# A change to a kernel

A Trainium2 kernel in raw Bass. Each change is traced through the code before it is run; then its result is given, and at the end why.

## The inputs

From the reference program:

~~~python
D_MODEL = 2048
BATCH = 1
SEQ = 256
DEPTH = 2
DEC_BATCH = 8
DEC_SEQ = 4
PAST_LEN = 2048
PAGE_SIZE = 128
N_MIXERS = 2
HEAD_SIZE = 64
N_HEADS = D_MODEL // HEAD_SIZE
DECAY_LORA = max(32, int(round(D_MODEL ** 0.5 * 1.8 / 32)) * 32)
AAA_LORA = max(32, int(round(D_MODEL ** 0.5 * 1.8 / 32)) * 32)
MV_LORA = max(32, int(round(D_MODEL ** 0.5 * 1.3 / 32)) * 32)
GATE_LORA = max(32, int(round(D_MODEL ** 0.8 * 0.6 / 32)) * 32)
GN_EPS = 64e-5
LN_EPS = 1e-5
POOL_WINDOWS = (2, 4, 8, 16)
POOL_GROUPS = len(POOL_WINDOWS)
POOL_GROUP_WIDTH = D_MODEL // POOL_GROUPS
POOL_BUF = max(POOL_WINDOWS) - 1
D_FF = int(math.ceil(8 * D_MODEL / 3 / 256)) * 256
ALPHA = (2 * DEPTH) ** 0.25
BETA = (8 * DEPTH) ** -0.25
N_RWKV = (DEPTH + N_MIXERS - 1) // N_MIXERS
N_POOL = DEPTH // N_MIXERS
kernel_name = "rwkv7_pool_interleaved_deepnorm_step"
_drawn_inputs = setup_inputs
def setup_inputs(seed: int = 0) -> dict:
    key = jax.random.key(seed)
    ks = iter(jax.random.split(key, 40))
    nrm = lambda shape, s: jax.random.normal(next(ks), shape, jnp.float32) * s
    D, H, N = D_MODEL, N_HEADS, HEAD_SIZE
    G, W = POOL_GROUPS, POOL_GROUP_WIDTH
    nv = max(N_RWKV - 1, 1)
    return {
        "x_prompt": nrm((BATCH, SEQ, D), 1.0),
        "x_sample": nrm((DEC_BATCH, DEC_SEQ, D), 1.0),
        "state_wkv": nrm((N_RWKV, DEC_BATCH, H, N, N), 0.3),
        "state_shift": nrm((N_RWKV, DEC_BATCH, D), 1.0),
        "state_pool": nrm((N_POOL, DEC_BATCH, POOL_BUF, D), 1.0),
        "ln_g": 1.0 + nrm((DEPTH, 2, D), 0.05),
        "ln_b": nrm((DEPTH, 2, D), 0.02),
        "rw_mu": jax.random.uniform(next(ks), (N_RWKV, 6, D), jnp.float32),
        "rw_wr": nrm((N_RWKV, D, D), D ** -0.5),
        "rw_wk": nrm((N_RWKV, D, D), D ** -0.5),
        "rw_wv": nrm((N_RWKV, D, D), D ** -0.5),
        "rw_wo": nrm((N_RWKV, D, D), D ** -0.5 * BETA),
        "rw_w0": jax.random.uniform(next(ks), (N_RWKV, D), jnp.float32, -3.0, 1.0),
        "rw_w1": nrm((N_RWKV, D, DECAY_LORA), D ** -0.5),
        "rw_w2": nrm((N_RWKV, DECAY_LORA, D), 0.1 * DECAY_LORA ** -0.5),
        "rw_a0": nrm((N_RWKV, D), 0.1),
        "rw_a1": nrm((N_RWKV, D, AAA_LORA), D ** -0.5),
        "rw_a2": nrm((N_RWKV, AAA_LORA, D), 0.3 * AAA_LORA ** -0.5),
        "rw_v0": nrm((nv, D), 0.1),
        "rw_v1": nrm((nv, D, MV_LORA), D ** -0.5),
        "rw_v2": nrm((nv, MV_LORA, D), 0.3 * MV_LORA ** -0.5),
        "rw_g1": nrm((N_RWKV, D, GATE_LORA), D ** -0.5),
        "rw_g2": nrm((N_RWKV, GATE_LORA, D), GATE_LORA ** -0.5),
        "rw_kk": 0.85 + nrm((N_RWKV, D), 0.05),
        "rw_ka": 1.0 + nrm((N_RWKV, D), 0.05),
        "rw_rk": nrm((N_RWKV, H, N), 0.1),
        "rw_gn_g": 1.0 + nrm((N_RWKV, D), 0.05),
        "rw_gn_b": nrm((N_RWKV, D), 0.02),
        "pool_w": nrm((N_POOL, G, W, W), W ** -0.5 * BETA),
        "pool_scale": 1.0 + nrm((N_POOL, D), 0.1),
        "ffn_w_in": nrm((DEPTH, D, 2 * D_FF), D ** -0.5),
        "ffn_w_down": nrm((DEPTH, D_FF, D), D_FF ** -0.5 * BETA),
    }
def setup_inputs(seed=0):
    import zlib
    import numpy as np
    out = dict(_drawn_inputs(seed))
    spreads = {}
    factors = {'rw_w1': 5.821, 'rw_w2': 5.273, 'rw_kk': 12.206, 'rw_gn_g': 5.953, 'rw_gn_b': 21.806}
    for name, (base, spread) in spreads.items():
        noise = np.random.default_rng([zlib.crc32(name.encode()), seed]).standard_normal(out[name].shape)
        drawn = base * np.exp(spread * noise) if base else spread * noise
        out[name] = jnp.asarray(drawn.astype(out[name].dtype))
    for name, factor in factors.items():
        out[name] = (out[name] * factor).astype(out[name].dtype)
    return out
~~~

## The kernel

This version passes the check below. Parts that the changes do not touch are left out, as marked.

~~~python
from contextlib import ExitStack
import numpy as np
import concourse.bass as bass
from concourse import mybir
F32 = mybir.dt.float32
F32R = mybir.dt.float32r
ACT = mybir.ActivationFunctionType
ALU = mybir.AluOpType
D = 2048
SEQ = 256
NSEQ, NSTEP = 8, 4
NS = NSEQ * NSTEP
T = SEQ + NS
# ... lines 14 to 16 left out
P = 128
KC = D // P
FC = FF // P
HG = FC // 2
# ... lines 21 to 23 left out
BUF = 15
ALPHA = 4.0 ** 0.25
# ... lines 26 to 28 left out
CH = 64
SLAB = dict(first=4, ffn0=24, pool=176, ffn1=180)
OUT = dict(first=0, o=20, ffn0=36, pool=156, ffn1=172)
FFN_SLABS, FFN_OUTS = 76, 60
# ... lines 33 to 36 left out
BESIDE = {1: "w", 2: "w", 3: "w", 4: "w", 5: "a", 6: "a", 7: "a", 8: "a", 9: "g", 10: "g", 11: "g", 12: "g", 14: "k",
# ... lines 38 to 45 left out
MU_ROW = dict(r=0, w=1, k=2, v=3, a=4, g=5)
PCOL = dict(w0=96, a0=112, k_k=128, k_a=144, r_k=160, gn_g=176, gn_b=192, scale=208, ln_g=256, ln_b=320)
def shape_constants():
# ... lines 49 to 52 left out
    perm = np.concatenate([c.astype(np.float32) for c in cols], 1)
# ... lines 54 to 59 left out
    notstart = np.ones(T)
    notstart[0:SEQ:CH] = 0
    notstart[SEQ::NSTEP] = 0
    half = lambda m: np.tile(m, (2, 1))
    ci, cj = np.arange(CH)[:, None], np.arange(CH)[None, :]
    wkv = [same & (i < j), same & (i <= j), half(ci < cj)] + [half(level(CH, m)) for m in (2, 4, 8, 16, 32)]
    wkv += [half(level(CH, 1).T), half(np.eye(CH))]
    wkv += [np.tile(s4 & up, (4, 1)), np.tile(s4 & upi, (4, 1)), np.tile(level(NS, 1).T, (4, 1)),
            np.tile(level(NS, 2), (4, 1)), np.tile(np.eye(NS), (4, 1)),
            np.tile(t4[:, None] // NSTEP == np.arange(NSEQ)[None, :], (4, 1)), np.tile(notstart, (P, 1))]
    wkv = np.concatenate([c.astype(np.float32) for c in wkv], 1)
    inv = np.ones((4, 16), np.float32)
# ... lines 72 to 78 stand in the diff
        self.eng, self.sem, self.per, self.i, self.n = eng, sem, per, 0, 0
    def turn(self, i):
        assert self.per == 0 or self.n in (0, self.per), self.n
        self.i, self.n = i, 0
    def __call__(self, ins):
        self.n += 1
        ins.then_inc(self.sem, 1)
        self.eng.wait_ge(self.sem, self.i * self.per + self.n)
def build(nc, x_prompt, x_sample, state_wkv, state_shift, state_pool, ln_g, ln_b, rw_mu, rw_wr, rw_wk, rw_wv,
          rw_wo, rw_w0, rw_w1, rw_w2, rw_a0, rw_a1, rw_a2, rw_g1, rw_g2, rw_kk, rw_ka, rw_rk, rw_gn_g, rw_gn_b,
          pool_w, pool_scale, ffn_w_in, ffn_w_down, c_perm, c_wkv, c_inv,
          y_prompt, y_sample, wkv_p, shift_p, pool_p, wkv_s, shift_s, pool_s):
    ctx = ExitStack()
    with ctx:
        base = (nc.sbuf_base + 31) // 32 * 32
        place = {}
        def at(name, shape, dt, offset):
            n = 4
            for s in shape[1:]:
                n *= s
            place[name] = (offset, offset + n)
            return nc.alloc_sbuf_tensor_at(name, shape, dt, offset=base + offset)
        def after(name):
            return place[name][1]
        def sem(name):
            return ctx.enter_context(nc.semaphore(name))
        RAW = at("RAW", [P, 4, 2048], F32, 0)
        WH = at("WH", [P, 2, 2048], F32R, after("RAW"))
        WL = at("WL", [P, 2, 2048], F32R, after("WH"))
        X = at("X", [P, KC, T + 1], F32, after("WL"))
        XPS = at("XPS", [P, KC, NS], F32, after("X"))
        PAR = at("PAR", [P, 3 * P], F32, after("XPS"))
        OMU = at("OMU", [P, 96], F32, after("PAR"))
        CP = at("CP", [P, 4 * P], F32, after("OMU"))
        TM = at("TM", [P, 2, T], F32, after("CP"))
        LHH = at("LHH", [P, 4, T], F32R, after("TM"))
        LHL = at("LHL", [P, 4, T], F32R, after("LHH"))
        MH = [None, None]
        ML = [None, None]
        MH[0] = at("MH0", [P, KC, T], F32R, after("LHL"))
        ML[0] = at("ML0", [P, KC, T], F32R, after("MH0"))
        MH[1] = at("MH1", [P, KC, T], F32R, after("ML0"))
        ML[1] = at("ML1", [P, KC, T], F32R, after("MH1"))
        R = at("R", [P, KC, T], F32, after("ML1"))
# ... lines 123 to 166 left out
        for b in range(2):
            z = Tiles()
            t = {n: ring(f"{n}_{b}", shape) for n, shape in TILES.items()}
            t |= {n: at(f"{n}_{b}", shape, F32, place[f"{o}_{b}"][0]) for n, (o, shape) in SHARED.items()}
# ... lines 171 to 177 left out
            pairs.append(z)
        hid = place["MH1"][0]
        HH = at("HH", [P, HG, T], F32R, hid)
        HL = at("HL", [P, HG, T], F32R, after("HH"))
        assert after("HL") <= after("XX")
# ... lines 183 to 197 stand in the diff
        SUM = at("SUM", [P, T], F32, place["LHH"][0])
        IDN = CP[:, 0:P]
        AVG = CP[:, P:2 * P]
        HEADS = CP[:, 2 * P:3 * P]
        HEADAVG = CP[:, 3 * P:4 * P]
# ... lines 203 to 225 left out
        def par(name, c):
            return PAR[:, bass.ds(PCOL[name] + c, 1)]
# ... lines 228 to 242 left out
        row_ready = sem("row_ready")
        out_free = sem("out_free")
# ... lines 245 to 267 left out
        hl_ready = sem("hl_ready")
# ... lines 269 to 351 left out
        def evicted(n):
            kind, at = OUTPUTS[n]
            return {"gate": (yg_ready, at + 1), "early": (early_ready, at + 1),
                    "late": (out_free, 4 + OUT["o"] + at + 1)}[kind]
        OUTPUTS = [("gate", c) for c in range(12)] + [("early", m) for m in range(KC)] + [("gate", c) for c in range(12, 16)]
# ... lines 357 to 363 stand in the diff
        @block.sync
        def _(sp):
            sp.dma_start(CP[:, :], c_perm).then_inc(const_in, 16)
            for b in range(4):
                cols = slice(b * 512, (b + 1) * 512)
                sp.dma_start(XROW[:, b, 0:2, :], x_prompt[0][:, cols].rearrange("(a p) n -> p a n", p=P))\
                  .then_inc(xrow_in[b], 16)
                sp.dma_start(XROW[0:NS, b, 2, :], x_sample.rearrange("b t d -> (b t) d")[:, cols])\
                  .then_inc(xrow_in[b], 16)
                sp.dma_start(XROW[NS:NS + NSEQ, b, 2, :], state_shift[0][:, cols]).then_inc(xrow_in[b], 16)
# ... lines 374 to 376 left out
            for n, name in enumerate(FIRST):
# ... lines 378 to 385 left out
                if n == 3:
                    sp.wait_ge(x_ready, KC)
                    sp.dma_start(XKEEP, X[:, :, 1:T + 1]).then_inc(xkept, 16)
# ... lines 389 to 403 left out
            sp.wait_ge(slab_used, 2 + SLAB["ffn0"])
# ... lines 405 to 438 left out
                                 RAW[:, j, 0:HH2 * P].rearrange("p (k m) -> p k m", k=HH2),
                                 w_down[r0:r0 + HH2 * P, bass.ds((2 * i + j // 2) * P, P)]
                                 .rearrange("(k p) m -> p k m", p=P))
            ffn(0)
            for j in range(4):
# ... lines 444 to 450 stand in the diff
            pool.sem_inc(x_bank_free, 6)
            for j in range(4):
                pool.sem_inc(raw_landed[j], 16)
            pool.sem_inc(hi_ready, SLAB["first"])
            pool.sem_inc(lo_ready, SLAB["first"] + 4)
            pool.sem_inc(slab_used, SLAB["first"] + 2)
            pool.sem_inc(out_free, 4)
            pool.sem_inc(hl_ready, 2)
            pool.sem_inc(pc_lo, 3)
            pool.sem_inc(pc_used, 3)
            for z in pairs:
                for steps in (z.pe, z.dve, z.act, z.npe, z.ndve, z.nact, z.dpe, z.ddve, z.dact):
                    pool.sem_inc(steps.sem, steps.n)
                pool.sem_inc(z.store_done, 1)
# ... lines 465 to 473 left out
            pool.dma_start(shift_p[0], x_prompt[0, SEQ - 1:SEQ, :]).then_inc(stores, 16)
            pool.dma_start(shift_s[0], x_sample[:, NSTEP - 1, :]).then_inc(stores, 16)
            pool.dma_start(pool_s[0][:, 0:BUF - NSTEP, :], state_pool[0][:, NSTEP:BUF, :]).then_inc(stores, 16)
# ... lines 477 to 483 left out
            def results(z, i, more):
# ... lines 485 to 502 left out
                pool.sem_inc(z.store_done, 1)
            pool.wait_ge(slab_used, 2 + SLAB["ffn0"])
# ... lines 505 to 507 left out
            states(pairs[1], 0)
            with pool.Fori(0, KC // 2 - 1) as i:
                for z in pairs:
                    results(z, i, True)
            for z in pairs:
                results(z, KC // 2 - 1, False)
# ... lines 514 to 520 stand in the diff
                        if k:
# ... lines 522 to 555 stand in the diff
                pool.dma_start(y_prompt[0].rearrange("(a p) d -> p a d", p=P)[:, :, cs], YROW[:, 0:2, cs])\
                    .then_inc(final_stores, 16)
                pool.dma_start(y_sample.rearrange("b t d -> (b t) d")[:, cs], YROW[0:NS, 2, cs])\
                    .then_inc(final_stores, 16)
            pool.wait_ge(final_stores, 16 * 8)
        @block.tensor
        def _(pe):
# ... lines 563 to 568 left out
            def take_bank(o):
                pe.wait_ge(out_free, o + 1)
# ... lines 571 to 623 left out
            def pair(z, p, i, part, done):
# ... lines 625 to 636 left out
                if part == DENSE:
                    def ready(steps, step, turn=0):
# ... lines 639 to 857 left out
            pe.wait_ge(out_free, 4 + len(FIRST))
            weave("D" * PHASES[DENSE], pair, (0, 0, DENSE))
            pe.wait_ge(wkv_const, 16)
            def units():
# ... lines 862 to 868 left out
                for e, (kind, m, a) in enumerate(UNITS):
# ... lines 870 to 889 left out
                    for k in range(4):
                        ins = three(bank[n % 2][:, 0:T], PH[slot][:, k * P:(k + 1) * P], PL[slot][:, k * P:(k + 1) * P],
                                    MH[0][:, k0 + k, :], ML[0][:, k0 + k, :], first and k == 0, last and k == 3)
                    ins.then_inc(pc_used, 1)
                    if last:
                        n += 1
                    yield
            out = units()
            turns("pe", pair, out)
# ... lines 899 to 906 stand in the diff
                        ins = pe.matmul(PS[5][:, 0:T], AVG, SQ[:, c, :], start=c == 0, stop=c == KC - 1)
                ins.then_inc(ln["var"], 1)
            def ffn(layer, lnk):
                for g in range(2):
                    s0 = SLAB[f"ffn{layer}"] + g * FFN_SLABS
                    o0 = OUT[f"ffn{layer}"] + g * FFN_OUTS
                    def up(j, k):
                        return three(PS[j][:, 0:T], WH[:, j % 2, k * P:(k + 1) * P], WL[:, j % 2, k * P:(k + 1) * P],
                                     MH[0][:, k, :], ML[0][:, k, :], k == 0, k == KC - 1)
# ... lines 916 to 921 left out
                    if g == 0:
                        take_slab(s0 + 1)
                        take_bank(o0 + 1)
                        for k in range(KC):
                            pe.wait_ge(ln["lo"], HALVED[lnk] + k + 1)
# ... lines 927 to 938 left out
                    def outputs(i, js):
                        for j in js:
                            c = 4 * i + j // 2
                            take_slab(s1 + 8 * i + j)
                            if j % 2 == 0:
                                take_bank(o1 + c)
                            for k in range(HH2):
                                kk = (j % 2) * HH2 + k
                                if kk == HG - 1 and isinstance(i, int):
                                    pe.wait_ge(hl_ready, hidden_before + HG)
                                ins = three(PS[j // 2][:, 0:T], WH[:, j % 2, k * P:(k + 1) * P],
                                            WL[:, j % 2, k * P:(k + 1) * P], HH[:, kk, :], HL[:, kk, :],
                                            kk == 0, kk == HG - 1)
                            ins.then_inc(slab_used, 1)
                    outputs(0, range(8))
                    with pe.Fori(1, KC // 4) as i:
                        outputs(i, range(8))
# ... lines 956 to 977 stand in the diff
                take_slab(SLAB["pool"] + j)
                for m in range(4):
                    o = OUT["pool"] + 4 * j + m
                    take_bank(o)
                    for k in range(4):
                        c = k * 512 + m * P
                        ins = three(PS[m][:, 0:T], WH[:, j % 2, c:c + P], WL[:, j % 2, c:c + P],
# ... lines 985 to 990 stand in the diff
            for q in range(4):
                pe.wait_ge(ln["done"], 3 * KC + 4 * q + 4)
                for a, n in enumerate((P, P, NS)):
                    z = 3 * q + a
                    if z >= 2:
                        pe.wait_ge(yrow_ready, z - 1)
                    for c in range(4):
                        ins = pe.transpose(PS[6 + z % 2][0:n, c * P:(c + 1) * P],
                                           X[:, 4 * q + c, 1 + a * P:1 + a * P + n], IDN)
                    ins.then_inc(yt["T"], 1)
        @block.scalar
        def _(act):
            def hi(q, j, s, n=2048, rows=P):
                act.wait_ge(raw_landed[j], 16 * (q + 1))
                act.wait_ge(slab_used, s + 1)
                act.activation(WH[0:rows, j % 2, 0:n], RAW[0:rows, j, 0:n], ACT.Copy).then_inc(hi_ready, 1)
            def mix_hi(name, c):
# ... lines 1008 to 1012 left out
                act.activation(MH[m][:, c, :], mixed, ACT.Copy).then_inc(mixhi_ready, 1)
            for c in range(KC):
                act.wait_ge(x_turned, c + 1)
                act.activation(X[:, c, 1:T + 1], PS[c % 6][:, 0:T], ACT.Copy).then_inc(x_ready, 1)
            act.wait_ge(omu_ready, 1)
            widths = [KC * DL if name in ("w", "a") else 2048 for name in FIRST]
            def first_hi(n):
                s = SLAB["first"] + n
                if n == 2:
                    act.wait_ge(raw_landed[s % 4], 16 * (s // 4 + 1))
                    act.activation(RH[:, :], RAW[:, s % 4, :], ACT.Copy).then_inc(hi_ready, 1)
                    return
                hi(s // 4, s % 4, s, widths[n])
            def low_rank(j, n, rows, f):
                act.wait_ge(slab_used, SLAB["first"] + 2 + n + 1)
                if j >= 2:
                    act.wait_ge(lhl_ready, j - 1)
                act.activation(R[0:rows, 14 + j % 2, :], PS[n % 4][0:rows, 0:T], f).then_inc(lh_ready, 1)
                act.wait_ge(lh_ready, j + 1)
                act.activation(LHH[0:rows, j, :], R[0:rows, 14 + j % 2, :], ACT.Copy).then_inc(lhh_ready, 1)
# ... lines 1033 to 1038 left out
            for n, name in enumerate(FIRST):
# ... lines 1040 to 1048 left out
                else:
                    c = int(name[1:])
                    act.wait_ge(slab_used, SLAB["first"] + 2 + max(n, 2 if n else 0) + 1)
                    if c >= 14:
                        act.wait_ge(lhl_ready, 4)
                    act.activation(R[:, c, :], PS[n % 4][:, 0:T], ACT.Copy).then_inc(out_free, 1)
# ... lines 1055 to 1057 left out
            def unit_hi(e):
                if e < len(UNITS):
# ... lines 1060 to 1062 left out
                    act.activation(PH[slot][:, :], PR[slot][:, :], ACT.Copy).then_inc(pc_hi, 1)
            def piece_hi(p, j):
# ... lines 1065 to 1073 left out
                act.activation(PH[slot][0:rows, 0:n], PR[slot][0:rows, 0:n], ACT.Copy).then_inc(pc_hi, 1)
# ... lines 1075 to 1192 left out
            def last_mix(c):
                if c % 4 == 0:
                    act.wait_ge(*place_given("v", c))
                act.activation(MIXV[:, c, :], X[:, c, 1:T + 1], ACT.Copy,
                               scale=OMU[:, MU_ROW["v"] * KC + c:MU_ROW["v"] * KC + c + 1]).then_inc(tm_ready, 1)
# ... lines 1198 to 1211 left out
            def units():
                unit_hi(2)
                n = 0
                for e in range(len(UNITS) + 1):
                    unit_hi(e + AHEAD)
                    if e:
                        kind, m, a = UNITS[e - 1]
                        if kind == "gate":
                            for c in range(2 * m, 2 * m + 2):
                                act.wait_ge(yg_ready, c + 1)
                                act.activation(MH[0][:, c, :], R[:, c, :], ACT.Copy).then_inc(ygh_ready, 1)
                        if kind == "early" and a == EARLY - 1:
                            act.wait_ge(pc_used, 3 + ALL + e)
                            act.activation(OP[:, m, :], (D0, D1)[m % 2][:, 0:T], ACT.Copy).then_inc(early_ready, 1)
# ... lines 1226 to 1233 left out
            def layer_norm(k, halves):
                for q in range(4):
                    act.wait_ge(ln["cen"], 4 * k + q + 1)
                    if q == 0:
                        act.activation(LNS[:, 1, 0:1], IDN[:, 0:1], ACT.Sqrt)
                    act.activation(SQ[:, 4 * q:4 * q + 4, :], X[:, 4 * q:4 * q + 4, 1:T + 1], ACT.Square)\
                       .then_inc(ln["sq"], 1)
                act.wait_ge(ln["var"], k + 1)
                act.activation(LNS[:, 0, :], PS[5][:, 0:T], ACT.Copy, bias=LN_EPS).then_inc(ln["sd"], 1)
                act.wait_ge(ln["sd"], 2 * k + 1)
                act.activation(LNS[:, 0, :], LNS[:, 0, :], ACT.Sqrt).then_inc(ln["sd"], 1)
                with act.Fori(0, KC) as c:
                    act.wait_ge(ln["scaled"], k * KC + c + 1)
                    xc = X[:, bass.ds(c, 1), 1:T + 1].rearrange("p a t -> p (a t)")
                    if halves:
                        act.activation(MH[0][:, bass.ds(c, 1), :].rearrange("p a t -> p (a t)"), xc, ACT.Identity,
                                       bias=par("ln_b", k * KC + c))
                    act.activation(xc, xc, ACT.Identity, bias=par("ln_b", k * KC + c)).then_inc(ln["done"], 1)
            def ffn(layer, n_after):
                for g in range(2):
                    s0 = SLAB[f"ffn{layer}"] + g * FFN_SLABS
                    o0 = OUT[f"ffn{layer}"] + g * FFN_OUTS
                    def up(i, last):
                        for j in range(4):
                            hi(s0 // 4 + i + (j + 2) // 4, (j + 2) % 4, s0 + 4 * i + j + 2,
                               HH2 * P if last and j >= 2 else 2048)
                            if j % 2:
# ... lines 1261 to 1265 left out
                                act.activation(TM[:, b, :], PS[j - 1][:, 0:T], ACT.Sigmoid).then_inc(sg_ready, 1)
                                act.wait_ge(hid_ready, n + 1)
                                act.activation(HH[:, bass.ds(hc, 1), :].rearrange("p a t -> p (a t)"), TM[:, b, :],
                                               ACT.Copy).then_inc(hh_ready, 1)
# ... lines 1270 to 1273 left out
                    with act.Fori(0, KC // 2 - 1) as i:
                        for j in range(4):
                            hi(s1 // 4 + i + (j + 2) // 4, (j + 2) % 4, s1 + 4 * i + j + 2, HH2 * P)
                    for j in range(4):
                        i = KC // 2 - 1
                        if j >= 2 and g == 1 and n_after == 0:
                            continue
                        hi(s1 // 4 + i + (j + 2) // 4, (j + 2) % 4, s1 + 4 * i + j + 2, HH2 * P if j < 2 else 2048)
# ... lines 1282 to 1317 stand in the diff
                dve.wait_ge(hi_ready, s + 1)
                dve.tensor_tensor(WL[0:rows, j % 2, 0:n], RAW[0:rows, j, 0:n], WH[0:rows, j % 2, 0:n].bitcast(F32),
                                  ALU.subtract).then_inc(lo_ready, 1)
            def mix(name, c):
                row = MU_ROW[name] * KC + c
                if MIX[name] * KC + c >= 2:
                    dve.wait_ge(mixlo_ready, MIX[name] * KC + c - 1)
                dve.scalar_tensor_tensor(out=TM[:, c % 2, :], in0=XX[:, c, :], scalar=PAR[:, row:row + 1],
                                         in1=X[:, c, 1:T + 1], op0=ALU.mult, op1=ALU.add).then_inc(mt_ready, 1)
# ... lines 1327 to 1332 left out
            dve.memset(X[:, :, 0:1], 0.0).then_inc(edge_ready, 1)
            dve.wait_ge(edge_ready, 1)
            for c in range(KC):
# ... lines 1336 to 1347 left out
                if c == 11:
                    dve.wait_ge(par_turned, 1)
                    dve.tensor_copy(PAR[:, 0:P + 96], PS[7][:, 0:P + 96])
                    dve.tensor_copy(PAR[:, 256:384], PS[7][:, 256:384]).then_inc(par_ready, 1)
                    dve.wait_ge(par_ready, 1)
                    dve.tensor_scalar(OMU[:, :], PAR[:, 0:96], -1.0, 1.0, ALU.mult, ALU.add).then_inc(omu_ready, 1)
# ... lines 1354 to 1363 left out
            def low_rank(j, rows):
                dve.wait_ge(lhh_ready, j + 1)
                dve.tensor_tensor(LHL[0:rows, j, :], R[0:rows, 14 + j % 2, :], LHH[0:rows, j, :].bitcast(F32),
                                  ALU.subtract).then_inc(lhl_ready, 1)
                dve.sem_inc(out_free, 1)
# ... lines 1369 to 1377 left out
            for n, name in enumerate(FIRST):
                if n in BESIDE:
                    m = BESIDE[n]
                    c0 = 4 * (n - min(q for q in BESIDE if BESIDE[q] == m))
# ... lines 1382 to 1400 left out
            def piece_lo(p, j):
# ... lines 1402 to 1408 left out
                dve.tensor_tensor(PL[slot][0:rows, 0:n], PR[slot][0:rows, 0:n], PH[slot][0:rows, 0:n].bitcast(F32),
                                  ALU.subtract).then_inc(pc_lo, 1)
            def pair(z, p, i, part, done):
# ... lines 1412 to 1414 left out
                def link(ins, step):
                    z.dve.done(ins, step)
                    await_step(z.dve, step)
                def norm(step):
# ... lines 1419 to 1425 left out
                    if step == "cen":
                        dve.wait_ge(z.npe.sem, z.npe.value("mean", done))
# ... lines 1428 to 1434 left out
                        z.ndve.done(dve.tensor_tensor(y, y, z.BON, ALU.add), "done")
                if part == DENSE:
                    slots = {0: 2, 1: 3, 2: 4, 3: 5, 4: 6, 6: 7, 7: 8, 8: 9, 9: 10}
                    for ph in range(PHASES[DENSE]):
                        if ph in slots:
                            piece_lo(p, slots[ph])
                        if ph == 9:
                            await_step(z.dact, "root")
                            z.ddve.done(dve.reciprocal(z.YT, z.YT), "inv")
                            await_step(z.ddve, "inv")
# ... lines 1445 to 1573 left out
            def last_mix(c):
# ... lines 1575 to 1579 left out
                dve.scalar_tensor_tensor(out=to[:, SEQ:T], in0=XPS[:, c, :], scalar=mu, in1=to[:, SEQ:T],
                                         op0=ALU.mult, op1=ALU.add).then_inc(mt_ready, 1)
# ... lines 1582 to 1592 left out
            def units():
# ... lines 1594 to 1598 left out
                for e in range(len(UNITS) + 2):
# ... lines 1600 to 1604 left out
                    if 0 < e <= len(UNITS):
# ... lines 1606 to 1609 left out
                                dve.wait_ge(z.ndve.sem, z.ndve.value("done", c // 2))
# ... lines 1611 to 1616 left out
                        if kind == "late":
                            dve.wait_ge(pc_used, 3 + ALL + e)
                            dve.tensor_tensor(X[:, m, 1:T + 1], X[:, m, 1:T + 1], (D0, D1)[m % 2][:, 0:T], ALU.add)\
                               .then_inc(out_free, 1)
                    unit_lo(e + AHEAD)
                    b = e - (len(UNITS) - KC)
                    if 0 <= b < 4:
                        cs = slice(4 * b, 4 * b + 4)
# ... lines 1625 to 1627 left out
                        dve.scalar_tensor_tensor(out=X[:, cs, 1:T + 1], in0=X[:, cs, 1:T + 1], scalar=ALPHA,
                                                 in1=OP[:, cs, :], op0=ALU.mult, op1=ALU.add).then_inc(added, 1)
                        dve.wait_ge(added, b + 1)
                    yield
            out = units()
            turns("dve", pair, out)
            for z in pairs:
                dve.wait_ge(z.ndve.sem, z.ndve.value("done", KC // 2 - 1))
# ... lines 1636 to 1651 stand in the diff
                dve.wait_ge(ln["cen"], 4 * k + 4)
                def scaled(c):
                    dve.scalar_tensor_tensor(out=xcur(c), in0=xcur(c), scalar=par("ln_g", k * KC + c),
                                             in1=LNS[:, 1, :], op0=ALU.mult, op1=ALU.mult).then_inc(ln["scaled"], 1)
                def low(c):
                    dve.wait_ge(ln["done"], k * KC + c + 1)
                    dve.tensor_tensor(one(ML[0], c), xcur(c), one(MH[0], c).bitcast(F32), ALU.subtract)\
                       .then_inc(ln["lo"], 1)
                if not halves:
                    with dve.Fori(0, KC) as c:
                        scaled(c)
                    return
                for c in range(3):
                    scaled(c)
                with dve.Fori(0, KC - 3) as c:
                    scaled(c + 3)
                    low(c)
                for c in range(KC - 3, KC):
                    low(c)
            def ffn(layer, n_after):
                for g in range(2):
                    s0 = SLAB[f"ffn{layer}"] + g * FFN_SLABS
                    o0 = OUT[f"ffn{layer}"] + g * FFN_OUTS
                    def up(i, last):
                        for j in range(4):
                            lo(s0 + 4 * i + j + 2, (j + 2) % 4, HH2 * P if last and j >= 2 else 2048)
                            if j % 2:
# ... lines 1679 to 1688 left out
                                dve.sem_inc(out_free, 2)
# ... lines 1690 to 1696 left out
                    def down(i, j):
                        c = 4 * i + j // 2
                        dve.wait_ge(slab_used, s1 + 8 * i + j + 3)
                        if g == 0:
                            ins = dve.scalar_tensor_tensor(out=xcur(c), in0=xcur(c), scalar=ALPHA,
                                                           in1=PS[j // 2][:, 0:T], op0=ALU.mult, op1=ALU.add)
                        else:
                            ins = dve.tensor_tensor(xcur(c), xcur(c), PS[j // 2][:, 0:T], ALU.add)
                        ins.then_inc(out_free, 1)
                    with dve.Fori(0, KC // 4 - 1) as i:
                        for j in range(8):
                            if j % 2:
                                down(i, j)
                            lo(s1 + 8 * i + j + 2, (j + 2) % 4, HH2 * P)
                    for j in range(8):
# ... lines 1712 to 1773 stand in the diff
                for a, n in enumerate((P, P, NS)):
                    z = 3 * q + a
                    dve.wait_ge(yt["T"], z + 1)
                    dve.tensor_copy(YROW[0:n, a, q * 512:(q + 1) * 512], PS[6 + z % 2][0:n, :]).then_inc(yrow_ready, 1)
_INS = ["x_prompt", "x_sample", "state_wkv", "state_shift", "state_pool", "ln_g", "ln_b", "rw_mu", "rw_wr", "rw_wk",
        "rw_wv", "rw_wo", "rw_w0", "rw_w1", "rw_w2", "rw_a0", "rw_a1", "rw_a2", "rw_g1", "rw_g2", "rw_kk", "rw_ka",
        "rw_rk", "rw_gn_g", "rw_gn_b", "pool_w", "pool_scale", "ffn_w_in", "ffn_w_down"]
_OUTS = [(1, SEQ, D), (NSEQ, NSTEP, D), (1, 1, H, HN, HN), (1, 1, D), (1, 1, BUF, D), (1, NSEQ, H, HN, HN),
         (1, NSEQ, D), (1, NSEQ, BUF, D)]
def kernel(**inputs):
# ... lines 1784 to 1790 left out
    for name, a in given:
        arrays[f"in_{name}"] = a
        args.append(nc.dram_tensor(f"in_{name}", a.shape, _mybir.dt.from_np(a.dtype), kind="ExternalInput").ap())
    for i, shape in enumerate(_OUTS):
        args.append(nc.dram_tensor(f"out_{i}", shape, F32, kind="ExternalOutput").ap())
# ... lines 1796 to 1798 left out
~~~

## The check

Each version is built for the chip and then run in the instruction-level simulator with its race detector on. The run must end, and the outputs must be finite and agree with the reference within bounds. A version can fail by a data race, a semaphore race, a deadlock, NaN or inf, wrong values, a read of memory that it has not written, or a refusal by the build. The simulator fills memory that was never written with NaN and refuses most reads of bytes that still belong to an earlier tile.

## Change 1, to the kernel above

~~~diff
--- before.py
+++ after.py
@@ -72,7 +72,14 @@
     for g in range(4):
         w = 2 << g
         inv[g] = w / np.minimum(w, np.arange(16) + 1).astype(np.float32)
-    return perm, wkv, np.tile(inv.reshape(1, 64), (P, 1)).astype(np.float32)
+    sel = np.zeros((P, 4, NSEQ, NSTEP), np.float32)
+    for g in range(4):
+        for b in range(NSEQ):
+            for t in range(NSTEP):
+                for u in range(max(0, 16 + t - (2 << g)), BUF):
+                    sel[b * BUF + u, g, b, t] = 1
+    inv = np.concatenate([np.tile(inv.reshape(1, 64), (P, 1)), sel.reshape(P, 128)], 1)
+    return perm, wkv, inv.astype(np.float32)
 NW = 256 + 8 * CH + 64 + 32 * 3 + 8 + T
 class Chain:
     def __init__(self, eng, sem, per=0):
@@ -183,15 +190,13 @@
         SQ = at("SQ", [P, KC, T], F32, hid)
         LNS = at("LNS", [P, 2, T], F32, after("SQ"))
         EP = [at("EP0", [P, KC, BUF + SEQ], F32, hid)]
-        EP.append(at("EP1", [P, KC, BUF + SEQ], F32, after("EP0")))
-        ES1 = at("ES1", [P, KC, NSEQ, BUF + NSTEP], F32, after("EP1"))
-        ES = [at("ES0", [P, KC, NSEQ, BUF + NSTEP], F32, after("ES1")), ES1]
-        assert place["ES0"][0] >= after("LNS")
-        CI = at("CI", [P, 4, 16], F32, after("ES0"))
+        EP.append(at("EP1", [P, KC, BUF + SEQ], F32, after("LNS")))
+        TR = at("TR", [48, D], F32, after("EP1"))
+        YN = at("YN", [P, KC, NS], F32, after("TR"))
+        CI = at("CI", [P, 192], F32, max(after("YN"), after("HL")))
         DP = at("DP", [P, KC, T], F32, after("CI"))
         PAST = at("PAST", [P, D], F32, place["DP"][0])
         assert after("DP") <= after("XX")
-        TR = at("TR", [48, D], F32, place["MH0"][0])
         YROW = at("YROW", [P, 3, D], F32, place["LNS"][1])
         assert after("YROW") <= after("XX")
         PS = [ctx.enter_context(nc.psum_tensor(f"PS{i}", [P, 512], F32)) for i in range(8)]
@@ -357,7 +362,7 @@
         OUTPUTS += [("late", m) for m in range(KC)]
         ln = {n: sem("ln_" + n) for n in ("x", "mean", "cen", "sq", "var", "sd", "rstd", "scaled", "done", "lo", "sum")}
         HALVED = {0: 0, 2: KC}
-        pl = {n: sem("pool_" + n) for n in ("pastT", "past", "ext", "d", "hi", "lo", "scaled", "trT", "self", "es")}
+        pl = {n: sem("pool_" + n) for n in ("pastT", "ext", "d", "hi", "lo", "trT", "self", "alpha")}
         tr_stored = sem("tr_stored")
         yt = {n: sem("yt_" + n) for n in ("T", "free")}
         block = ctx.enter_context(nc.Block())
@@ -444,7 +449,7 @@
                 slab(SLAB["pool"] + j, j, RAW[:, j, :].rearrange("p (k m) -> p k m", k=4),
                      pool_w[0, j].rearrange("(k p) m -> p k m", p=P))
             ffn(1)
-        past_go, past_in, inv_in, tr_ready = sem("past_go"), sem("past_in"), sem("inv_in"), sem("tr_ready")
+        past_in, inv_in, tr_ready = sem("past_in"), sem("inv_in"), sem("tr_ready")
         yrow_ready = sem("yrow_ready")
         @block.gpsimd
         def _(pool):
@@ -514,7 +519,7 @@
             pool.sem_inc(wkv_done, 1)
             pool.wait_ge(wkv_done, 2)
             pool.dma_start(X[:, :, 1:T + 1], XKEEP).then_inc(xback, 16)
-            def sums(k, ready, at):
+            def sums(k, n, ready, at):
                 for c in range(KC):
                     pool.wait_ge(ready, at + c + 1)
                     if c == 0:
@@ -522,34 +527,15 @@
                             pool.wait_ge(ln["mean"], k)
                         ins = pool.tensor_copy(SUM[:, :], X[:, 0, 1:T + 1])
                     else:
-                        pool.wait_ge(ln["x"], KC * k + c)
+                        pool.wait_ge(ln["x"], KC * n + c)
                         ins = pool.tensor_tensor(SUM[:, :], SUM[:, :], X[:, c, 1:T + 1], ALU.add)
                     ins.then_inc(ln["x"], 1)
-            sums(0, out_free, 4 + OUT["o"])
-            sums(1, out_free, 4 + OUT["ffn0"] + 2 * FFN_OUTS - KC)
-            pool.wait_ge(past_go, 2)
+            sums(0, 0, out_free, 4 + OUT["o"])
             pool.dma_start(PAST[0:NSEQ * BUF, :], state_pool[0].rearrange("b t d -> (b t) d")).then_inc(past_in, 16)
-            pool.dma_start(CI[:, :, :], c_inv.rearrange("p (g t) -> p g t", g=4)).then_inc(inv_in, 16)
-            pool.wait_ge(ln["done"], 2 * KC)
-            def window(lv, c0, c1):
-                d, m = 1 << lv, (2 << lv) - 1
-                a, b = [ES[n][:, c0:c1, :, :].rearrange("p c b t -> p (c b) t") for n in (lv % 2, (lv + 1) % 2)]
-                pool.tensor_tensor(b[:, :, m:], a[:, :, m:], a[:, :, m - d:BUF + NSTEP - d], ALU.add)\
-                    .then_inc(pl["es"], 1)
-            for n, (c0, c1) in enumerate(((0, 4), (4, KC))):
-                pool.wait_ge(pl["past"], c1 // 4)
-                for c in range(c0, c1):
-                    ins = pool.tensor_copy(ES[0][:, c, :, BUF:],
-                                           X[:, c, SEQ + 1:T + 1].rearrange("p (b t) -> p b t", b=NSEQ))
-                ins.then_inc(pl["es"], 1)
-                pool.wait_ge(pl["es"], 2 * n + 1)
-                window(0, c0, c1)
-            for lv in range(1, 4):
-                pool.wait_ge(pl["es"], lv + 3)
-                window(lv, 4 * lv, KC)
+            pool.dma_start(CI[:, :], c_inv).then_inc(inv_in, 16)
+            sums(1, 1, out_free, 4 + OUT["ffn0"] + 2 * FFN_OUTS - KC)
             pool.wait_ge(stores, 16 * 3)
-            sums(2, pl["scaled"], 2)
-            sums(3, out_free, 4 + OUT["ffn1"] + 2 * FFN_OUTS - KC)
+            sums(3, 2, out_free, 4 + OUT["ffn1"] + 2 * FFN_OUTS - KC)
             for q in range(4):
                 cs = slice(q * 512, (q + 1) * 512)
                 pool.wait_ge(yrow_ready, 3 * q + 3)
@@ -899,8 +885,19 @@
             for _ in out:
                 pass
             def layer_norm(k):
-                pe.wait_ge(ln["x"], KC * (k + 1))
-                pe.matmul(PS[4][:, 0:T], AVG, SUM[:, :], start=True, stop=True).then_inc(ln["mean"], 1)
+                if k == 2:
+                    mean_of(3)
+                else:
+                    pe.wait_ge(ln["x"], KC * (k + 1 if k < 2 else k))
+                    pe.matmul(PS[4][:, 0:T], AVG, SUM[:, :], start=True, stop=True).then_inc(ln["mean"], 1)
+                if k == 1:
+                    pe.wait_ge(past_in, 16)
+                    pe.wait_ge(inv_in, 16)
+                    for c in range(KC):
+                        g = c // 4
+                        ins = pe.matmul(PS[6][:, c * NS:(c + 1) * NS], PAST[0:NSEQ * BUF, c * P:(c + 1) * P],
+                                        CI[0:NSEQ * BUF, 64 + g * NS:64 + (g + 1) * NS], start=True, stop=True)
+                    ins.then_inc(pl["pastT"], 1)
                 for q in range(4):
                     pe.wait_ge(ln["sq"], 4 * k + q + 1)
                     for c in range(4 * q, 4 * q + 4):
@@ -956,22 +953,19 @@
             layer_norm(0)
             ffn(0, 0)
             layer_norm(1)
-            pe.wait_ge(past_in, 16)
-            for c in range(KC):
-                if c % 4 == 0 and c >= 8:
-                    pe.wait_ge(pl["past"], c // 4 - 1)
-                ins = pe.transpose(PS[6 + c // 4 % 2][:, (c % 4) * P:(c % 4) * P + NSEQ * BUF],
-                                   PAST[0:NSEQ * BUF, c * P:(c + 1) * P], CP[0:NSEQ * BUF, 0:NSEQ * BUF])
-                if c % 4 == 3:
-                    ins.then_inc(pl["pastT"], 1)
             pe.wait_ge(ln["done"], 2 * KC)
-            pe.wait_ge(pl["past"], 4)
             for q in range(4):
                 if q >= 2:
                     pe.wait_ge(tr_ready, q - 1)
                 for c in range(4):
-                    ins = pe.transpose(PS[6 + q % 2][0:48, c * P:(c + 1) * P], X[:, 4 * q + c, T + 1 - 48:T + 1], IDN)
+                    ins = pe.transpose(PS[(7, 5)[q % 2]][0:48, c * P:(c + 1) * P], X[:, 4 * q + c, T + 1 - 48:T + 1], IDN)
                 ins.then_inc(pl["trT"], 1)
+            def mean_of(j):
+                for n in range(4 * j, 4 * j + 4):
+                    pe.wait_ge(out_free, 4 + OUT["pool"] + n + 1)
+                    ins = pe.matmul(PS[4][:, 0:T], AVG, X[:, n, 1:T + 1], start=n == 0, stop=n == KC - 1)
+                if j == 3:
+                    ins.then_inc(ln["mean"], 1)
             pe.wait_ge(out_free, OUT["pool"] + 4)
             for j in range(4):
                 pe.wait_ge(pl["lo"], j + 1)
@@ -985,6 +979,8 @@
                                     MH[0][:, 4 * j + k, :], ML[0][:, 4 * j + k, :], k == 0, k == 3)
                     ins.then_inc(row_ready, 1)
                 pe.drain().then_inc(slab_used, 1)
+                if j:
+                    mean_of(j - 1)
             layer_norm(2)
             ffn(1, 2)
             layer_norm(3)
@@ -1282,36 +1278,38 @@
             layer_norm(0, True)
             ffn(0, 2048)
             layer_norm(1, False)
-            for q in range(4):
-                act.wait_ge(pl["pastT"], q + 1)
-                for c in range(4 * q, 4 * q + 4):
-                    ins = act.activation(ES[0][:, c, :, 0:BUF],
-                                         PS[6 + q % 2][:, (c % 4) * P:(c % 4) * P + NSEQ * BUF]
-                                         .rearrange("p (b t) -> p b t", b=NSEQ), ACT.Copy)
-                ins.then_inc(pl["past"], 1)
+            def pool_hi(g):
+                gs = slice(4 * g, 4 * g + 4)
+                act.wait_ge(pl["d"], g + 1)
+                act.activation(MH[0][:, gs, :], DP[:, gs, :], ACT.Copy).then_inc(pl["hi"], 1)
+            def pool_alpha(g):
+                xs = X[:, 4 * g:4 * g + 4, 1:T + 1]
+                act.wait_ge(pl["trT"], g + 1)
+                act.activation(xs, xs, ACT.Copy, scale=ALPHA).then_inc(pl["alpha"], 1)
+            def pool_slab(j):
+                hi(SLAB["pool"] // 4 + j // 4, j % 4, SLAB["pool"] + j)
+            pool_hi(0)
+            pool_alpha(0)
             for q in range(4):
                 act.wait_ge(pl["trT"], q + 1)
-                act.activation(TR[:, q * 512:(q + 1) * 512], PS[6 + q % 2][0:48, :], ACT.Copy).then_inc(tr_ready, 1)
+                act.activation(TR[:, q * 512:(q + 1) * 512], PS[(7, 5)[q % 2]][0:48, :], ACT.Copy).then_inc(tr_ready, 1)
+            pool_hi(1)
+            pool_alpha(1)
             act.wait_ge(tr_ready, 4)
             act.dma_start(pool_p[0, 0], TR[1:16, :]).then_inc(tr_stored, 16)
             act.dma_start(pool_s[0][:, BUF - NSTEP:BUF, :], TR[16:48, :]).then_inc(tr_stored, 16)
-            act.wait_ge(tr_stored, 32)
-            for g in range(4):
-                act.wait_ge(pl["d"], g + 1)
-                act.activation(MH[0][:, 4 * g:4 * g + 4, :], DP[:, 4 * g:4 * g + 4, :], ACT.Copy)\
-                   .then_inc(pl["hi"], 1)
-            for j in range(4):
-                q = SLAB["pool"] // 4 + (j + 2) // 4
-                hi(q, (j + 2) % 4, SLAB["pool"] + j + 2)
-                for m in range(4):
-                    n = 4 * j + m
-                    act.wait_ge(row_ready, 0 + n + 1)
-                    act.wait_ge(pl["scaled"], n + 1)
-                    act.activation(TM[:, n % 2, :], PS[m][:, 0:T], ACT.Copy, scale=PAR[:, PCOL["scale"] + n:PCOL["scale"] + n + 1])\
-                       .then_inc(out_free, 1)
+            pool_hi(2)
+            pool_slab(2)
+            pool_alpha(2)
+            pool_hi(3)
+            pool_slab(3)
+            pool_alpha(3)
+            pool_slab(4)
+            pool_slab(5)
             layer_norm(2, True)
             ffn(1, 0)
             layer_norm(3, False)
+            act.wait_ge(tr_stored, 32)
         @block.vector
         def _(dve):
             def lo(s, j, n=2048, rows=P):
@@ -1636,16 +1634,16 @@
             dve.sem_inc(wkv_done, 1)
             for _ in out:
                 pass
-            lo(SLAB["ffn0"], 0)
-            lo(SLAB["ffn0"] + 1, 1)
             def xcur(c):
                 return X[:, bass.ds(c, 1), 1:T + 1].rearrange("p a t -> p (a t)")
-            def layer_norm(k, halves):
+            def layer_norm(k, halves, beside=None):
                 dve.wait_ge(ln["mean"], k + 1)
                 for q in range(4):
                     xs = X[:, 4 * q:4 * q + 4, 1:T + 1]
                     dve.tensor_tensor(xs, xs, PS[4][:, 0:T].unsqueeze(1).broadcast_to([P, 4, T]), ALU.subtract)\
                        .then_inc(ln["cen"], 1)
+                if beside is not None:
+                    beside()
                 dve.wait_ge(ln["sd"], 2 * k + 2)
                 dve.reciprocal(LNS[:, 1, :], LNS[:, 0, :]).then_inc(ln["rstd"], 1)
                 dve.wait_ge(ln["rstd"], k + 1)
@@ -1712,62 +1710,84 @@
                         i = KC // 4 - 1
                         if j % 2:
                             down(i, j)
-                        if not (j >= 6 and g == 1 and n_after == 0):
+                        if not (j >= 6 and g == 1 and n_after == 0) and not (j == 7 and g == 1):
                             lo(s1 + 8 * i + j + 2, (j + 2) % 4, HH2 * P if j < 6 else 2048)
-            layer_norm(0, True)
+            def first_slabs():
+                lo(SLAB["ffn0"], 0)
+                lo(SLAB["ffn0"] + 1, 1)
+            def before_pool():
+                lo(SLAB["pool"] + 1, 1)
+                dve.memset(EP[1][:, :, 0:BUF], 0.0)
+                dve.memset(X[:, :, 0:1], 0.0).then_inc(pl["ext"], 1)
+            layer_norm(0, True, first_slabs)
             ffn(0, 2048)
-            dve.wait_ge(out_free, 4 + OUT["pool"])
-            dve.sem_inc(past_go, 2)
-            layer_norm(1, False)
+            layer_norm(1, False, before_pool)
+            link = Chain(dve, pl["self"])
+            dve.wait_ge(pl["ext"], 1)
+            dve.wait_ge(pl["pastT"], 1)
+            dve.wait_ge(inv_in, 16)
             dve.wait_ge(ln["done"], 2 * KC)
-            link = Chain(dve, pl["self"])
-            dve.memset(EP[1][:, :, 0:BUF], 0.0)
-            dve.memset(X[:, :, 0:1], 0.0).then_inc(pl["ext"], 1)
-            dve.wait_ge(pl["ext"], 1)
-            dve.wait_ge(pl["pastT"], 4)
-            dve.wait_ge(inv_in, 16)
+            new = X[:, :, SEQ + 1:T + 1]
+            YT4 = YN[:, :, :].rearrange("p c (b t) -> p c b t", t=NSTEP)
+            link(dve.tensor_tensor(YN[:, :, 1:NS], new[:, :, 1:NS], new[:, :, 0:NS - 1], ALU.add))
+            link(dve.tensor_copy(YT4[:, :, :, 0], new.rearrange("p c (b t) -> p c b t", t=NSTEP)[:, :, :, 0]))
+            for t in (2, 3):
+                dve.tensor_tensor(YT4[:, 4:KC, :, t], YT4[:, 4:KC, :, t], YT4[:, 4:KC, :, t - 2], ALU.add)\
+                   .then_inc(pl["self"], 1)
+            link.n += 2
+            dve.wait_ge(pl["self"], link.n)
+            yn = YN[:, :, :].rearrange("p c n -> p (c n)")
+            link(dve.tensor_tensor(yn, yn, PS[6][:, 0:KC * NS], ALU.add))
             def low(g):
                 gs = slice(4 * g, 4 * g + 4)
                 dve.wait_ge(pl["hi"], g + 1)
                 dve.tensor_tensor(ML[0][:, gs, :], DP[:, gs, :], MH[0][:, gs, :].bitcast(F32), ALU.subtract)\
                    .then_inc(pl["lo"], 1)
-            for lv in range(4):
-                d, f = 1 << lv, 4 * lv
-                a, b = lv % 2, (lv + 1) % 2
-                m = (2 << lv) - 1
-                if lv == 0:
-                    link(dve.tensor_tensor(EP[1][:, 0:4, BUF:], X[:, 0:4, 1:SEQ + 1], X[:, 0:4, 0:SEQ], ALU.add))
-                else:
-                    link(dve.tensor_tensor(EP[b][:, f:KC, m:], EP[a][:, f:KC, m:], EP[a][:, f:KC, m - d:BUF + SEQ - d],
-                                           ALU.add))
-                win = 2 << lv
+            def doubled(lv):
+                d, f, m = 1 << lv, 4 * lv, (2 << lv) - 1
+                a, b = EP[lv % 2], EP[(lv + 1) % 2]
+                link(dve.tensor_tensor(b[:, f:KC, m:], a[:, f:KC, m:], a[:, f:KC, m - d:BUF + SEQ - d], ALU.add))
+            def differences(lv):
+                win, b = 2 << lv, EP[(lv + 1) % 2]
                 gs = slice(4 * lv, 4 * lv + 4)
-                link(dve.tensor_tensor(EP[b][:, gs, BUF:BUF + 16], EP[b][:, gs, BUF:BUF + 16],
-                                       CI[:, lv, :].unsqueeze(1).broadcast_to([P, 4, 16]), ALU.mult))
-                dve.scalar_tensor_tensor(out=DP[:, gs, 0:SEQ], in0=EP[b][:, gs, BUF:], scalar=1.0 / win,
+                link(dve.tensor_tensor(b[:, gs, BUF:BUF + 16], b[:, gs, BUF:BUF + 16],
+                                       CI[:, 16 * lv:16 * lv + 16].unsqueeze(1).broadcast_to([P, 4, 16]), ALU.mult))
+                dve.scalar_tensor_tensor(out=DP[:, gs, 0:SEQ], in0=b[:, gs, BUF:], scalar=1.0 / win,
                                          in1=X[:, gs, 1:SEQ + 1], op0=ALU.mult, op1=ALU.subtract)
-                if lv == 0:
-                    link(dve.tensor_tensor(EP[1][:, 4:KC, BUF:], X[:, 4:KC, 1:SEQ + 1], X[:, 4:KC, 0:SEQ], ALU.add))
-                dve.wait_ge(pl["es"], lv + 4 if lv else 2)
-                for c in range(4 * lv, 4 * lv + 4):
-                    ins = dve.scalar_tensor_tensor(
-                        out=DP[:, c, SEQ:T].rearrange("p (b t) -> p b t", b=NSEQ), in0=ES[b][:, c, :, BUF:],
-                        scalar=1.0 / win, in1=X[:, c, SEQ + 1:T + 1].rearrange("p (b t) -> p b t", b=NSEQ),
-                        op0=ALU.mult, op1=ALU.subtract)
-                ins.then_inc(pl["d"], 1)
-                if lv:
-                    low(lv - 1)
-            low(3)
-            dve.sem_inc(pl["scaled"], 2)
-            for j in range(4):
-                lo(SLAB["pool"] + j + 2, (j + 2) % 4)
+                dve.scalar_tensor_tensor(out=DP[:, gs, SEQ:T], in0=YN[:, gs, :], scalar=1.0 / win,
+                                         in1=X[:, gs, SEQ + 1:T + 1], op0=ALU.mult, op1=ALU.subtract)\
+                   .then_inc(pl["d"], 1)
+            def outputs(j):
+                dve.wait_ge(pl["alpha"], j + 1)
                 for m in range(4):
                     n = 4 * j + m
-                    dve.wait_ge(out_free, 4 + OUT["pool"] + n + 1)
-                    dve.scalar_tensor_tensor(out=X[:, n, 1:T + 1], in0=X[:, n, 1:T + 1], scalar=ALPHA,
-                                             in1=TM[:, n % 2, :], op0=ALU.mult, op1=ALU.add).then_inc(pl["scaled"], 1)
-            dve.wait_ge(pl["scaled"], 2 + KC)
-            layer_norm(2, True)
+                    dve.wait_ge(row_ready, n + 1)
+                    dve.scalar_tensor_tensor(out=X[:, n, 1:T + 1], in0=PS[m][:, 0:T], scalar=par("scale", n),
+                                             in1=X[:, n, 1:T + 1], op0=ALU.mult, op1=ALU.add).then_inc(out_free, 1)
+            link(dve.tensor_tensor(EP[1][:, 0:4, BUF:], X[:, 0:4, 1:SEQ + 1], X[:, 0:4, 0:SEQ], ALU.add))
+            differences(0)
+            link(dve.tensor_tensor(EP[1][:, 4:KC, BUF:], X[:, 4:KC, 1:SEQ + 1], X[:, 4:KC, 0:SEQ], ALU.add))
+            low(0)
+            doubled(1)
+            differences(1)
+            doubled(2)
+            low(1)
+            outputs(0)
+            differences(2)
+            lo(SLAB["pool"] + 2, 2)
+            doubled(3)
+            low(2)
+            outputs(1)
+            differences(3)
+            lo(SLAB["pool"] + 3, 3)
+            low(3)
+            outputs(2)
+            lo(SLAB["pool"] + 4, 0)
+            outputs(3)
+            def after_pool():
+                lo(SLAB["pool"] + 5, 1)
+            dve.wait_ge(out_free, 4 + OUT["pool"] + KC)
+            layer_norm(2, True, after_pool)
             ffn(1, 0)
             layer_norm(3, False)
             for q in range(4):
~~~

### Trace

1. The hunks in order.
- `shape_constants`: `sel` [P,4,8,4] is appended to `inv`, giving c_inv [128,192].
- Layout: EP1 moves after LNS. TR leaves MH0 and goes after EP1. YN is new, ES is gone, CI is [P,192] at `max(after("YN"), after("HL"))`, and DP and PAST follow it.
- Semaphores: `past`, `scaled`, `es` and `past_go` go; `alpha` comes.
- gpsimd: sample windows and `sums(2)` are removed. PAST and CI load after `sums(0)`.
- PE: selection matmuls into PS[6], TR transposes into PS[7]/PS[5], and the third mean accumulated from X in PS[4].
- ACT: hi, alpha and slabs interleaved; `wait_ge(tr_stored, 32)` moves to the end.
- DVE: `first_slabs`, `before_pool` and `after_pool` run inside the norms; YN windows; `outputs(j)` reads PSUM directly.

2. Sample windows. Is `sel` right? For window 2, t=0, u starts at 14, so one past row is added; t=1 has none. For window 16, t=0 gives u=0..14, which with x0 makes 16 terms. For window 4, t=3 starts at 15, so none. In YN, columns 1..31 get adjacent sums, then every t=0 is replaced by x0. Groups 1..3 add YT[0] at t=2 and YT[1] at t=3, giving 3 and 4 new terms. The two adds do not read each other's output. `link.n += 2` matches two increments. Column b*4+t agrees in `sel`, YN and PS[6]. The values are right.

3. PS[6]: 16 outputs of 32 columns make 512 fp32, one bank. Operands are PAST rows 0..119 and CI rows 0..119. Each group is a single `start=True` matmul, so cleared bits on other columns lose no data. The DVE add has one PSUM input and waits `pl["pastT"]` 1. PE waits `past_in` and `inv_in` at 16.

4. Offsets from hid, with T=288 and HG=22 (D_FF=5632, FC=44). HH is 0..25344 and HL 25344..50688. SQ ends at 18432, LNS at 20736. EP0 is 0..17344, EP1 20736..38080, TR 38080..46272, YN 46272..48320. CI is 50688..51456, DP 51456..69888, PAST 51456..59648.

5. Can the early PAST and CI loads hit live data? They lie above HL, so ffn0 does not touch them. `sums(0)` has waited for all late outputs in `out_free`, and DVE's OP reads precede those adds. Placement of OP and the pair tiles is in omitted lines. DVE overwrites PAST through DP only after `pastT`.

6. Sum counters. `sums(1,1)` waits ln["x"] at 16+c and mean 1; PE waits 32. `sums(3,2)` waits 32+c and mean 3; PE's k=3 waits 48. For k=2, `mean_of(3)` gives the third mean increment. The counters match.

7. Does the split mean keep its partial sum? `start` is true only at n=0. Matmuls between quarters write PS[0..3], other banks than PS[4]. Each read of X waits for `out_free` 4+156+n+1, which `outputs` raises. Centering waits for mean 3. No reset intervenes.

8. Prompt windows. EP1 columns 0..14 are zero and 15.. hold pair sums. `doubled(1)` reads from 1 and writes EP0 from 3. `doubled(2)` reads from 3 and writes EP1 from 7. `doubled(3)` reads from 7 and writes EP0 from 15. Each is linked. SQ under EP0 has been read by PE before ln["done"] 32.

9. Could `pool_alpha(g)` scale X too early? It follows `pool_hi(g)`, which waits `d` g+1, and waits trT g+1. The YN reads are before d=1, and the X groups 1..3 pair sum precedes d=2. `outputs(g)` waits alpha g+1. Ordered.

10. Deadlock run. PE j=0 needs low(0) and yields row_ready 4. `outputs(0)` needs that and alpha 1. ACT's slab 178 needs slab_used 179, which j=0's use gives; slab 179 follows j=1, whose low(1) precedes `outputs(0)`. PE j=1 takes banks that `outputs(0)` frees; `mean_of(0)` needs the same. `outputs(1)` follows lo of slab 178; j=2 then has low(2). Slab 180 needs j=2's use, and slab 181 needs j=3's; its lo runs in `after_pool`. The transposes at q=2,3 wait tr_ready 1 and 2, reached after `pool_alpha(0)`, which needs only trT 1. No cycle appears.

11. Moved lo's. The last down of ffn0 skips j=7 at g=1, which is slab 177, and `before_pool` does `lo(SLAB["pool"] + 1, 1)`. `first_slabs` does both ffn0 slabs during the first norm, before PE's ffn. Slab 181 is done by `after_pool`. Each is done once.

12. TR stores. ACT issues `act.dma_start(pool_p[0, 0], TR[1:16, :])` and `act.dma_start(pool_s[0][:, BUF - NSTEP:BUF, :], TR[16:48, :])`, each raising only `tr_stored`. The removed `act.wait_ge(tr_stored, 32)` stood before MH0 was rewritten. TR has left MH0, but who next writes 38080..46272? YN is above and LNS below. ffn(1) writes HL chunks of 1152 bytes from 25344: chunk 11 spans 38016..39168 and meets TR on partitions 0..47, and chunks 12 to 18 follow.

13. Does anything order those HL writes after the DMA reads? tr_ready only shows the copies into TR. The DVE path to ffn(1) waits `out_free`, `ln` and slab semaphores, none raised by these DMAs. ACT's wait comes after `layer_norm(3, False)`, past ffn(1). gpsimd waits `stores`, a different semaphore. The old code's only shown wait on `tr_stored` was the removed one; some lines of ffn are omitted but unchanged. As the Trainium skill's DMA page states, the ordering available is the full completion semaphore, so issue from ACT orders nothing. This is a read by DMA against a write by VectorE with no edge. In time they are probably far apart, since the rest of the pool layer and a norm lie between.

14. Forecast: the arithmetic, counters and bank use hold. The one fault is TR under HL during ffn(1), unordered on every schedule. A happens-before race detector should report it even though the bytes would likely have left in time. A pass would require the detector to consider only overlap in simulated time.

Verdict before the run: it fails with a data race (chance of passing: 23 in 100).

### Result

The version failed with a data race.

~~~text
RaceCondition: Single-core race (core 0)
WRITE(HL_172) without proper synchronization with prior op READ(TR_177) that updates tr_stored to 16, but this WRITE only waited on tr_stored >= 0. The prior op is SDMA packets on HWDGE queue of Activation (qActDynamicHW) engines 0,1,2,3,4,5,6,7,8,9,10,11,12,13,14 (#0 on engine 0).
Prior Instruction I-16610 : ACT DMACopy wait:S[tr_ready]>=4 out=[dt.float32@out_4_set:[[2048, 15], [1, 2048]]] in=[dt.float32@TR_177_set+2048:[[2048, 15], [1, 2048]]] queue=qActDynamicHW mode=Copy oob_is_err=True cce_op=AluOpType.bypass single_packet=False ant_dge_precooked=True  update:S[tr_stored]+=16
Current Instruction I-20598 : DVE TensorTensor out=[dt.float32r@HL_172_set:R[DVE_tmp_20607][[6336, 128], [1, 288]]] in=[dt.float32@TM_57_set+288:[[576, 128], [1, 288]], dt.float32@HH_171_set:R[DVE_tmp_20605][[6336, 128], [1, 288]]] op=AluOpType.subtract  update:S[hl_ready]++1
~~~

## Trying a fix

Steps 12 and 13 found this fault. The message's WRITE is the VectorE `HL_172` subtract, and `tr_stored >= 0` is its missing wait; the READ is the 15-row `TR_177` store. A repair must give VectorE the full 32 before `ffn(1, 0)`, which also covers `YROW` over `TR`.

~~~diff
--- before.py
+++ after.py
@@ -1789,4 +1789,5 @@
             dve.wait_ge(out_free, 4 + OUT["pool"] + KC)
             layer_norm(2, True, after_pool)
+            dve.wait_ge(tr_stored, 32)
             ffn(1, 0)
             layer_norm(3, False)
~~~

Both stores raise `tr_stored` by 16, so 32 means that both have read `TR`, and every later VectorE write to `HL` and `YROW` follows the wait. ACT issues the stores before `pool_hi(2)`, without needing anything from VectorE's `ffn(1, 0)`, so no cycle arises. ACT's final wait stays. The remaining risk is a second fault in the second feed-forward layer or the output rows that the stopped run never reached. Chance of passing: 86 in 100.

The patched version passed the check.

The run confirms that no race remains in the simulator, there and in the code after it; the patched version was not run on a chip. The patch cures the fault and keeps the whole change. It gives up any overlap of the two stores with VectorE's work in `ffn(1, 0)`, including the `HL` chunks below 11, which do not meet `TR`. The repair did not have to stand before all of `ffn(1, 0)`: an order on the full 32 ahead of the first write to chunk 11 would also do, and it could reach VectorE through another engine that has waited. The `YROW` copies follow the same wait, so no other place needs mending.

## Why change 1 failed

The deciding rule comes from the DMA page of the Trainium skill: only the full completion count shows that a DMA has finished, not its issue or its queue. Before the change `TR` lay in `MH0`, and ACT waited for that count before it rewrote `MH0`.

On a chip the ordering is equally missing, and a late store would send `HL` values to `pool_p` or `pool_s`. Most of the pool layer and a norm lie between, so corruption there is uncertain and was not run.

The trace in hindsight. The forecast was right. Step 13 decided it, on the overlap computed in step 12, and both hold. Step 5 rests on left-out lines for the placement of `OP` and the pair tiles, and step 13 on unprinted parts of `ffn`; the message settles step 13. The patched version keeps the rest of the change, so the placement that step 5 left open and the deadlock run of step 10 meet no objection from the simulator. Step 14's reserve about overlap in simulated time is also settled: the checker reported the missing order. Its words "The one fault is TR under HL" are too narrow: `YROW` takes bytes 20736..45312 and so meets `TR` as well, and its VectorE copies lacked the same order after the stores.

To carry over. When a buffer that a DMA reads is moved, or its completion wait is postponed, list in bytes every tile that now shares its place, and check that each next write is ordered after the DMA's full count, by a wait of its own engine or through another engine that has waited.
